# A change to a kernel

A Trainium2 kernel in Tile. Each change is traced through the code before it is run; then its result is given, and at the end why.

## The reference

~~~python
import jax, jax.numpy as jnp
from jax import lax
import numpy as np
D_MODEL = 1024
BATCH = 1
SEQ = 512
DEPTH = 1
CHUNK = 64
D_RNN = 1280
RNN_HEADS = 20
RNN_HEAD_DIM = D_RNN // RNN_HEADS
CONV_WIDTH = 4
LRU_C = 8.0
D_SGU = 1024
SGU_GROUPS = 8
SGU_GROUP_DIM = D_SGU // SGU_GROUPS
SGU_BLOCK = 128
N_BRANCH = 2
D_FF = 4 * D_MODEL
D_IN = 2 * D_RNN + 2 * D_SGU + N_BRANCH * D_MODEL
EPS = 1e-6
kernel_name = "hybrid_rglru_sgu_gated_encoder"
def rmsnorm(x, g):
    xf = x.astype(jnp.float32)
    y = xf * lax.rsqrt(jnp.mean(xf * xf, axis=-1, keepdims=True) + EPS)
    return (y * g.astype(jnp.float32)).astype(x.dtype)
def layernorm(x, g, b):
    xf = x.astype(jnp.float32)
    mu = jnp.mean(xf, axis=-1, keepdims=True)
    xc = xf - mu
    y = xc * lax.rsqrt(jnp.mean(xc * xc, axis=-1, keepdims=True) + EPS)
    return (y * g.astype(jnp.float32) + b.astype(jnp.float32)).astype(x.dtype)
def causal_depthwise_conv(x, w, b):
    s = x.shape[1]
    xp = jnp.pad(x, ((0, 0), (CONV_WIDTH - 1, 0), (0, 0)))
    y = b
    for k in range(CONV_WIDTH):
        y = y + xp[:, k:k + s, :] * w[k]
    return y
def rg_lru(x, w_a, b_a, w_x, b_x, lam):
    bsz, s, _ = x.shape
    xh = x.reshape(bsz, s, RNN_HEADS, RNN_HEAD_DIM)
    r = jax.nn.sigmoid(jnp.einsum('bshi,hij->bshj', xh, w_a) + b_a).reshape(bsz, s, D_RNN)
    i = jax.nn.sigmoid(jnp.einsum('bshi,hij->bshj', xh, w_x) + b_x).reshape(bsz, s, D_RNN)
    log_a = (-LRU_C * r.astype(jnp.float32)) * jax.nn.softplus(-lam.astype(jnp.float32))
    a = jnp.exp(log_a)
    norm = jnp.sqrt(-jnp.expm1(2.0 * log_a))
    u = norm * (i * x).astype(jnp.float32)
    def combine(left, right):
        a_l, b_l = left
        a_r, b_r = right
        return a_l * a_r, a_r * b_l + b_r
    _, h = lax.associative_scan(combine, (a, u), axis=1)
    return h.astype(x.dtype)
def spatial_gating(u, v, w_s, b_s, ln_g, ln_b):
    bsz, s, _ = u.shape
    nblk = s // SGU_BLOCK
    v = layernorm(v, ln_g, ln_b)
    vb = v.reshape(bsz, nblk, SGU_BLOCK, SGU_GROUPS, SGU_GROUP_DIM)
    chunk_id = jnp.arange(SGU_BLOCK) // CHUNK
    mask = (chunk_id[:, None] >= chunk_id[None, :]).astype(w_s.dtype)
    mixed = jnp.einsum('gts,bnsgc->bntgc', w_s * mask, vb)
    mixed = mixed + jnp.transpose(b_s)[None, None, :, :, None]
    return u * mixed.reshape(bsz, s, D_SGU)
def hybrid_layer(x, norm_mix_g, w_in, conv_w, conv_b, lru_w_a, lru_b_a, lru_w_x, lru_b_x,
                 lru_lambda, sgu_ln_g, sgu_ln_b, sgu_w_s, sgu_b_s, w_branch_a, w_branch_b,
                 w_out, norm_ffn_g, w_up, w_down):
    h = rmsnorm(x, norm_mix_g)
    proj = jnp.einsum('bsd,de->bse', h, w_in)
    cuts = np.cumsum([D_RNN, D_RNN, D_SGU, D_SGU, D_MODEL])
    x_rnn, g_rnn, u, v, gate_a, gate_b = jnp.split(proj, cuts, axis=-1)
    xr = causal_depthwise_conv(x_rnn, conv_w, conv_b)
    ya = rg_lru(xr, lru_w_a, lru_b_a, lru_w_x, lru_b_x, lru_lambda) * jax.nn.gelu(g_rnn)
    ya = jnp.einsum('bsr,rd->bsd', ya, w_branch_a)
    yb = spatial_gating(jax.nn.gelu(u), jax.nn.gelu(v), sgu_w_s, sgu_b_s, sgu_ln_g, sgu_ln_b)
    yb = jnp.einsum('bsc,cd->bsd', yb, w_branch_b)
    merged = jax.nn.sigmoid(gate_a) * ya + jax.nn.sigmoid(gate_b) * yb
    x = x + jnp.einsum('bsd,de->bse', merged, w_out)
    h2 = rmsnorm(x, norm_ffn_g)
    f = jnp.square(jax.nn.relu(jnp.einsum('bsd,df->bsf', h2, w_up)))
    return x + jnp.einsum('bsf,fd->bsd', f, w_down)
def setup_inputs(seed: int = 0) -> dict:
    key = jax.random.key(seed)
    ks = jax.random.split(key, 24)
    f32 = jnp.float32
    def nrm(k, shape, scale):
        return jax.random.normal(k, shape, f32) * scale
    a_c = jax.random.uniform(ks[7], (DEPTH, D_RNN), f32, 0.9, 0.999)
    a0 = a_c ** (1.0 / LRU_C)
    lru_lambda = jnp.log(a0) - jnp.log1p(-a0)
    return {
        "x": nrm(ks[0], (BATCH, SEQ, D_MODEL), 1.0),
        "norm_mix_g": 1.0 + nrm(ks[1], (DEPTH, D_MODEL), 0.02),
        "w_in": nrm(ks[2], (DEPTH, D_MODEL, D_IN), D_MODEL ** -0.5),
        "conv_w": nrm(ks[3], (DEPTH, CONV_WIDTH, D_RNN), CONV_WIDTH ** -0.5),
        "conv_b": nrm(ks[4], (DEPTH, D_RNN), 0.02),
        "lru_w_a": nrm(ks[5], (DEPTH, RNN_HEADS, RNN_HEAD_DIM, RNN_HEAD_DIM), RNN_HEAD_DIM ** -0.5),
        "lru_b_a": nrm(ks[6], (DEPTH, RNN_HEADS, RNN_HEAD_DIM), 0.02),
        "lru_w_x": nrm(ks[8], (DEPTH, RNN_HEADS, RNN_HEAD_DIM, RNN_HEAD_DIM), RNN_HEAD_DIM ** -0.5),
        "lru_b_x": nrm(ks[9], (DEPTH, RNN_HEADS, RNN_HEAD_DIM), 0.02),
        "lru_lambda": lru_lambda,
        "sgu_ln_g": 1.0 + nrm(ks[10], (DEPTH, D_SGU), 0.02),
        "sgu_ln_b": nrm(ks[11], (DEPTH, D_SGU), 0.02),
        "sgu_w_s": nrm(ks[12], (DEPTH, SGU_GROUPS, SGU_BLOCK, SGU_BLOCK), SGU_BLOCK ** -0.5),
        "sgu_b_s": 1.0 + nrm(ks[13], (DEPTH, SGU_GROUPS, SGU_BLOCK), 0.02),
        "w_branch_a": nrm(ks[14], (DEPTH, D_RNN, D_MODEL), D_RNN ** -0.5),
        "w_branch_b": nrm(ks[15], (DEPTH, D_SGU, D_MODEL), D_SGU ** -0.5),
        "w_out": nrm(ks[16], (DEPTH, D_MODEL, D_MODEL), D_MODEL ** -0.5),
        "norm_ffn_g": 1.0 + nrm(ks[17], (DEPTH, D_MODEL), 0.02),
        "w_up": nrm(ks[18], (DEPTH, D_MODEL, D_FF), D_MODEL ** -0.5),
        "w_down": nrm(ks[19], (DEPTH, D_FF, D_MODEL), D_FF ** -0.5),
        "final_norm_g": 1.0 + nrm(ks[20], (D_MODEL,), 0.02),
    }
def reference(x, norm_mix_g, w_in, conv_w, conv_b, lru_w_a, lru_b_a, lru_w_x, lru_b_x,
              lru_lambda, sgu_ln_g, sgu_ln_b, sgu_w_s, sgu_b_s, w_branch_a, w_branch_b,
              w_out, norm_ffn_g, w_up, w_down, final_norm_g):
    for l in range(DEPTH):
        x = hybrid_layer(x, norm_mix_g[l], w_in[l], conv_w[l], conv_b[l], lru_w_a[l], lru_b_a[l],
                         lru_w_x[l], lru_b_x[l], lru_lambda[l], sgu_ln_g[l], sgu_ln_b[l],
                         sgu_w_s[l], sgu_b_s[l], w_branch_a[l], w_branch_b[l], w_out[l],
                         norm_ffn_g[l], w_up[l], w_down[l])
    return rmsnorm(x, final_norm_g)
_first_inputs = setup_inputs
def setup_inputs(seed=0):
    import zlib
    import numpy as np
    out = dict(_first_inputs(seed))
    spreads = {}
    factors = {'norm_mix_g': 3.885,
     'lru_b_a': 60.502,
     'lru_b_x': 51.103,
     'sgu_ln_g': 36.175,
     'sgu_ln_b': 33.39,
     'sgu_b_s': 29.128,
     'norm_ffn_g': 14.147,
     'final_norm_g': 8.813,
     'conv_b': 7.129}
    for name, (base, spread) in spreads.items():
        noise = np.random.default_rng([zlib.crc32(name.encode()), seed]).standard_normal(out[name].shape)
        drawn = base * np.exp(spread * noise) if base else spread * noise
        out[name] = __import__('jax').numpy.asarray(drawn.astype(out[name].dtype))
    for name, factor in factors.items():
        out[name] = (out[name] * factor).astype(out[name].dtype)
    return out
_narrow_inputs = setup_inputs
def setup_inputs(seed=0):
    out = dict(_narrow_inputs(seed))
    wider = {'conv_b': 3.97,
     'lru_b_a': 4.02,
     'lru_b_x': 4.13,
     'sgu_ln_g': 4.03,
     'sgu_ln_b': 4.03,
     'sgu_b_s': 4.01,
     'final_norm_g': 3.35}
    for name, times in wider.items():
        mean = out[name].mean()
        out[name] = (mean + times * (out[name] - mean)).astype(out[name].dtype)
    return out
_drawn_inputs = setup_inputs
def setup_inputs(seed=0):
    import zlib
    import numpy as np
    out = dict(_drawn_inputs(seed))
    spreads = {}
    factors = {}
    for name, (base, spread) in spreads.items():
        noise = np.random.default_rng([zlib.crc32(name.encode()), seed]).standard_normal(out[name].shape)
        drawn = base * np.exp(spread * noise) if base else spread * noise
        out[name] = __import__('jax').numpy.asarray(drawn.astype(out[name].dtype))
    for name, factor in factors.items():
        out[name] = (out[name] * factor).astype(out[name].dtype)
    return out
~~~

## The kernel

This version passes the check below.

~~~python
from contextlib import ExitStack
import numpy as np
import concourse.bass as bass
import concourse.tile as tile
from concourse import mybir
from concourse.masks import make_identity
from concourse._compat import with_exitstack
F32 = mybir.dt.float32
F32R = mybir.dt.float32r
AF = mybir.ActivationFunctionType
ALU = mybir.AluOpType
P = 128
T = 512
D = 1024
KT = D // P
R = 1280
RT = R // P
NB = T // P
G = 8
FF = 4096
NCH = 4
FT = FF // NCH // P
EPS = 1e-6
UB = 8
WARM = 10
ORDER = (
    "gb0 x0 gb1 g0 gb2 x1 gb3 g1 gb4 x2 bb0 g2 bb1 x3 gb5 g3 bb2 x4 gb6 g4 bb3 x5 gb7 g5 bb4 x6 ga0 g6 "
    "bb5 x7 ga1 g7 bb6 x8 ga2 g8 bb7 x9 ga3 g9 ga4 ga5 ga6 ga7 ba0 ba1 ba2 ba3 ba4 ba5 ba6 ba7"
)
ORDER = [(s[:-1], int(s[-1])) for s in ORDER.split()]
C_GMIX = 0
C_GFFN = C_GMIX + KT
C_CW = C_GFFN + KT
C_CB = C_CW + 4 * RT
C_BA = C_CB + RT
C_BX = C_BA + RT
C_LAM = C_BX + RT
C_BS = C_LAM + RT
NPAR = C_BS + G
PRODUCTS = ("p1", "p2", "p5", "p6", "p3", "p7", "p4")
HK = KT // 2
HT = T // 2
AHEAD = 120
def mlp_steps():
    steps = [("up", 0, j) for j in range(FT)]
    for c in range(NCH):
        more = [("up", c + 1, j) for j in range(FT)] if c + 1 < NCH else []
        for q in PRODUCTS:
            steps.append(("dn", c, q))
            steps += more[:1]
            more = more[1:]
        steps += more
    return steps
@with_exitstack
def trunk(ctx: ExitStack, tc: tile.TileContext, xT, wall, wdn, lruw, wsT, par, ln, out):
    nc = tc.nc
    n_units = wall.shape[0]
    const = ctx.enter_context(tc.tile_pool(name="const", bufs=1))
    wp = ctx.enter_context(tc.tile_pool(name="wp", bufs=3))
    ps_stack = ExitStack()
    ps = ps_stack.enter_context(tc.tile_pool(name="ps", bufs=8, space=bass.MemoryType.PSUM, reuse_waits="tile"))
    x_stack, t_stack = ExitStack(), ExitStack()
    xp = x_stack.enter_context(tc.tile_pool(name="xp", bufs=24, side="right", reuse_waits="tile"))
    tp = t_stack.enter_context(tc.tile_pool(name="tp", bufs=52, reuse_waits="tile"))
    def t2(name, dt=F32, shape=None):
        return tp.tile(shape or [P, T], dt, tag="t2", name=name)
    def tx(name, dt=F32):
        return xp.tile([P, T], dt, tag="tx", name=name)
    def psum(name):
        return ps.tile([P, T], F32, tag="ps", name=name)
    par_sb = const.tile([P, NPAR], F32, name="par_sb")
    def pc(i):
        return par_sb[:, i : i + 1]
    ones = const.tile([P, P], F32, name="ones")
    nc.vector.memset(ones, 1.0 / D)
    warm = psum("warm")
    for _ in range(WARM):
        nc.tensor.matmul(warm[:, 0:P], ones, ones, start=True, stop=True)
    eps_t = const.tile([P, 1], F32, name="eps_t")
    nc.vector.memset(eps_t, EPS)
    first_table = const.tile([P, 1], F32, name="first_table")
    nc.scalar.activation(first_table, eps_t, AF.Sqrt)
    def split(src, hi, lo, scale=None):
        if scale is None:
            nc.scalar.activation(hi, src, AF.Copy)
            nc.vector.tensor_tensor(out=lo, in0=src, in1=hi.bitcast(F32), op=ALU.subtract)
        else:
            nc.scalar.activation(hi, src, AF.Copy, scale=scale)
            nc.vector.scalar_tensor_tensor(
                out=lo, in0=src, scalar=scale, in1=hi.bitcast(F32), op0=ALU.mult, op1=ALU.subtract
            )
    def parts(name, src, scale=None, shape=None, new=None):
        if new is None:
            hi, lo = t2(f"{name}h", F32R, shape), t2(f"{name}l", F32R, shape)
        else:
            hi, lo = new(f"{name}h", F32R), new(f"{name}l", F32R)
        split(src, hi, lo, scale)
        return hi, lo
    now = [0]
    due = {}
    mp = [None]
    def later(n, fn):
        due.setdefault(now[0] + n, []).append(fn)
    def tick():
        now[0] += 1
        for fn in due.pop(now[0], []):
            fn()
    n_first = n_units - NCH * FT
    items = [("u", u) for u in range(n_first)]
    steps = mlp_steps()
    for s in steps:
        if s[0] == "up":
            items.append(("u", n_first + s[1] * FT + s[2]))
        else:
            items += [("d", s[1], s[2], h) for h in range(2)]
    raws, ready, summed = {}, {}, set()
    dn_raw = {}
    pos = [0]
    def load_item(n, pieces=1):
        if n >= len(items) or items[n][0] != "u" or n in raws:
            return
        u = items[n][1]
        raws[n] = wp.tile([P, UB * P], F32, tag="wraw", name=f"wraw{u}")
        w = UB * P // pieces
        for i in range(pieces):
            nc.sync.dma_start(out=raws[n][:, i * w : (i + 1) * w], in_=wall[u][:, i * w : (i + 1) * w])
    def load_down(c, j):
        if c >= NCH:
            return
        q, h = ("b11", "b21", "b12", "b22")[j // 2], j % 2
        t = dn_raw[c, q, h] = mp[0].tile([P, 2 * T], F32, tag="raw", name=f"raw{c}{q}{h}", bufs=8)
        nc.sync.dma_start(out=t, in_=wdn[c, j])
    def sum_item(n):
        if n >= len(items) or items[n][0] != "d" or n in summed:
            return
        summed.add(n)
        _, c, q, h = items[n]
        terms = {
            "p5": ("b12", "b12", "b11"), "p6": ("b12", "b22", "b12"), "p7": ("b11", "b12", "b11"), "p4": ("b21", "b21", "b12")
        }.get(q)
        if terms:
            out_, in0, in1 = (dn_raw[c, x, h] for x in terms)
            nc.vector.tensor_tensor(out=out_, in0=in0, in1=in1, op=ALU.subtract)
    def by_dma(n):
        kind = items[n][0]
        return n >= n_first and (kind == "u" or (items[n][1] == NCH - 1 and items[n][2] in ("p2", "p6", "p3", "p4")))
    def split_item(n, pieces=1):
        if n >= len(items) or n in ready:
            return
        hi = wp.tile([P, UB * P], F32R, tag="whi", name=f"whi{n}", bufs=4)
        lo = wp.tile([P, UB * P], F32R, tag="wlo", name=f"wlo{n}", bufs=4)
        if items[n][0] == "u":
            src = raws.pop(n)
        else:
            _, c, q, h = items[n]
            sum_item(n)
            src = dn_raw[c, {"p1": "b11", "p2": "b21", "p5": "b12", "p6": "b12", "p3": "b22", "p7": "b11", "p4": "b21"}[q], h]
        if by_dma(n):
            nc.scalar.activation(hi, src, AF.Copy)
            nc.scalar.activation(lo, hi.bitcast(F32), AF.Copy, scale=-1.0)
            nc.gpsimd.dma_start(out=lo, in_=src, accum_op=ALU.add)
        else:
            w = UB * P // pieces
            for i in range(pieces):
                sl = slice(i * w, (i + 1) * w)
                split(src[:, sl], hi[:, sl], lo[:, sl])
        ready[n] = (hi, lo)
    def item():
        n = pos[0]
        pos[0] += 1
        ready.pop(n - 1, None)
        ahead = 3 if n < n_first - 1 else 4
        for i in range(ahead):
            split_item(n + i)
        for i in range(ahead, ahead + 2):
            sum_item(n + i)
        for i in range(ahead, 6):
            load_item(n + i)
        return ready[n]
    block = [UB, None]
    def blocks(n=1):
        if block[0] == UB:
            block[:] = [0, item()]
        sl = slice(block[0] * P, (block[0] + n) * P)
        block[0] += n
        return block[1][0][:, sl], block[1][1][:, sl]
    def mm3(acc, lhs, rhs, start, stop):
        nc.tensor.matmul(acc, lhs[0], rhs[0], start=start, stop=False)
        nc.tensor.matmul(acc, lhs[0], rhs[1], start=False, stop=False)
        nc.tensor.matmul(acc, lhs[1], rhs[0], start=False, stop=stop)
    def col_tile(name, mov):
        acc = psum(name)
        n = len(mov)
        for k in range(n):
            mm3(acc, blocks(), mov[k], k == 0, k == n - 1)
        return acc
    xts = [t2(f"xt{k}") for k in range(KT)]
    def load_x(k):
        nc.sync.dma_start(out=xts[k], in_=xT[k])
    nc.sync.dma_start(out=par_sb, in_=par)
    load_x(0)
    load_item(0, 2)
    load_x(1)
    load_x(2)
    load_item(1)
    load_x(3)
    load_x(4)
    load_item(2)
    for k in range(5, KT):
        load_x(k)
    xg = [None] * KT
    ssq = t2("ssq")
    def x_in(k):
        xg[k] = parts(f"xg{k}", xts[k], pc(C_GMIX + k), new=tx)
    def x_sq(k):
        if k == 0:
            nc.gpsimd.tensor_tensor(out=ssq, in0=xts[k], in1=xts[k], op=ALU.mult)
        else:
            sq = t2(f"sq{k}")
            nc.scalar.activation(sq, xts[k], AF.Square)
            nc.gpsimd.tensor_tensor(out=ssq, in0=ssq, in1=sq, op=ALU.add)
    with tc.manual_schedule():
        x_in(0)
        split_item(0, 2)
    r_tok = const.tile([P, NB], F32, name="r_tok")
    r_b = const.tile([P, T], F32, name="r_b")
    def rms_in():
        ms_t = psum("ms_t")
        for b in range(NB):
            nc.tensor.matmul(
                ms_t[:, 2 * b : 2 * b + 2], ssq[:, b * P : (b + 1) * P], ones[:, 0:2], start=True, stop=True
            )
        ms_b = psum("ms_b")
        nc.tensor.matmul(ms_b, ones, ssq, start=True, stop=True)
        nc.scalar.activation(
            r_tok, ms_t[:, 0 : 2 * NB].rearrange("p (b c) -> p b c", c=2)[:, :, 0], AF.Sqrt, bias=eps_t
        )
        nc.scalar.activation(r_b, ms_b, AF.Sqrt, bias=eps_t)
        nc.vector.reciprocal(r_tok, r_tok)
        nc.vector.reciprocal(r_b, r_b)
    def tok_half(name, h, mid=None):
        acc = [psum(f"{name}{h}_{b}") for b in range(NB)]
        for k in range(KT):
            if mid is not None:
                mid(k)
            w = blocks(4)
            for i, (wi, xi) in enumerate(((0, 0), (1, 0), (0, 1))):
                for b in range(NB):
                    nc.tensor.matmul(
                        acc[b], xg[k][xi][:, b * P : (b + 1) * P], w[wi],
                        start=k == 0 and i == 0, stop=k == KT - 1 and i == 2,
                    )
            if k % 2:
                tick()
        return acc
    def first(k):
        if k + 1 < KT:
            x_in(k + 1)
        if k < 6:
            x_sq(k)
        if k == 4:
            x_sq(6)
            x_sq(7)
        if k == KT - 1:
            rms_in()
    v_t = [[t2(f"v{b}_{h}") for h in range(2)] for b in range(NB)]
    u_t = [[tx(f"u{b}_{h}") for h in range(2)] for b in range(NB)]
    stats = const.tile([P, NB, 2, 6], F32, name="stats")
    mv = const.tile([P, NB, 2], F32, name="mv")
    rstd = const.tile([P, NB], F32, name="rstd")
    def v_out(h, acc):
        for b in range(NB):
            nc.scalar.activation(v_t[b][h], acc[b], AF.Gelu_apprx_tanh, scale=r_tok[:, b : b + 1])
            nc.vector.bn_stats(out=stats[:, b, h, :], in_=v_t[b][h])
    def v_stats():
        for b in range(NB):
            nc.vector.bn_aggr(out=mv[:, b, :], in_=stats[:, b, :, :].rearrange("p a c -> p (a c)"))
        nc.scalar.activation(rstd, mv[:, :, 1], AF.Sqrt, bias=eps_t)
        nc.vector.reciprocal(rstd, rstd)
    def u_out(h, acc):
        for b in range(NB):
            nc.scalar.activation(u_t[b][h], acc[b], AF.Gelu_apprx_tanh, scale=r_tok[:, b : b + 1])
    ln_sb = [[None, None], [None, None]]
    ws = []
    lw = []
    ident = const.tile([P, P], F32, name="ident")
    def side_loads():
        for i in range(2):
            for h in range(2):
                t = ln_sb[i][h] = t2(f"ln{i}_{h}")
                nc.scalar.dma_start(out=t, in_=ln[i : i + 1, h * T : (h + 1) * T].partition_broadcast(P))
        make_identity(nc, ident)
    def ws_in(i):
        raw = t2(f"wsr{i}")
        nc.scalar.dma_start(out=raw, in_=wsT[:, i * T : (i + 1) * T])
        nc.gpsimd.memset(raw.rearrange("p (g t) -> p g t", t=P)[64:128, :, 0:64], 0.0)
        later(1, lambda: ws.append(parts(f"ws{i}", raw)))
    def lw_in(i):
        raw = t2(f"lwr{i}")
        nc.scalar.dma_start(out=raw, in_=lruw[:, i * T : (i + 1) * T])
        later(1, lambda: lw.append(parts(f"lw{i}", raw)))
    def lru_block(j, n):
        s = (j % 2) * 2 + n
        return tuple(a[:, s * P : (s + 1) * P] for a in lw[j // 2])
    sp = const.tile([P, RT], F32, name="sp")
    ea = const.tile([P, RT], F32, name="ea")
    q = const.tile([P, RT], F32, name="q")
    q2 = const.tile([P, RT], F32, name="q2")
    cneg = const.tile([P, RT], F32, name="cneg")
    cpos = const.tile([P, RT], F32, name="cpos")
    def decay():
        lam = wp.tile([P, RT], F32, tag="wraw", name="lam")
        nc.sync.dma_start(out=lam, in_=par[:, C_LAM : C_LAM + RT])
        nc.scalar.activation(ea, lam, AF.Abs)
        nc.scalar.activation(ea, ea, AF.Exp, scale=-1.0)
        nc.vector.tensor_scalar(out=q, in0=ea, scalar1=2.0, scalar2=None, op0=ALU.add)
        nc.vector.reciprocal(q, q)
        nc.vector.tensor_tensor(out=q, in0=q, in1=ea, op=ALU.mult)
        nc.vector.tensor_tensor(out=q2, in0=q, in1=q, op=ALU.mult)
        nc.vector.memset(sp, 1.0 / 17.0)
        for n in range(15, 0, -2):
            nc.vector.tensor_tensor(out=sp, in0=sp, in1=q2, op=ALU.mult)
            nc.vector.tensor_scalar(out=sp, in0=sp, scalar1=1.0 / n, scalar2=None, op0=ALU.add)
        nc.vector.tensor_tensor(out=sp, in0=sp, in1=q, op=ALU.mult)
        nc.vector.tensor_scalar(out=q, in0=lam, scalar1=-1.0, scalar2=0.0, op0=ALU.mult, op1=ALU.max)
        nc.vector.scalar_tensor_tensor(out=sp, in0=sp, scalar=2.0, in1=q, op0=ALU.mult, op1=ALU.add)
        nc.vector.tensor_scalar(out=cneg, in0=sp, scalar1=-8.0, scalar2=None, op0=ALU.mult)
        nc.vector.tensor_scalar(out=cpos, in0=sp, scalar1=8.0, scalar2=None, op0=ALU.mult)
    vn = {}
    def norm_v(g):
        h, c0 = divmod(g * P, T)
        t = t2(f"vn{g}", F32, [P, NB, P])
        for b in range(NB):
            nc.vector.tensor_scalar(
                out=t[:, b, :], in0=v_t[b][h][:, c0 : c0 + P], scalar1=mv[:, b, 0:1], scalar2=rstd[:, b : b + 1],
                op0=ALU.subtract, op1=ALU.mult,
            )
        gl, bl = (ln_sb[i][h][:, c0 : c0 + P].unsqueeze(1).broadcast_to([P, NB, P]) for i in range(2))
        nc.vector.tensor_tensor(out=t, in0=t, in1=gl, op=ALU.mult)
        nc.vector.tensor_tensor(out=t, in0=t, in1=bl, op=ALU.add)
        vn[g] = parts(f"vn{g}", t, None, [P, NB, P])
    yb = [None] * G
    def mix(g):
        h, c0 = divmod(g * P, T)
        wg = tuple(a[:, (g % 4) * P : (g % 4 + 1) * P] for a in ws[g // 4])
        acc = psum(f"mix{g}")
        mm3(acc, wg, vn.pop(g), True, True)
        ybt = t2(f"ybt{g}", F32, [P, NB, P])
        for b in range(NB):
            nc.vector.scalar_tensor_tensor(
                out=ybt[:, b, :], in0=acc[:, b * P : (b + 1) * P], scalar=pc(C_BS + g),
                in1=u_t[b][h][:, c0 : c0 + P], op0=ALU.add, op1=ALU.mult,
            )
        def turn():
            tr = psum(f"ybT{g}")
            for b in range(NB):
                nc.tensor.transpose(tr[:, b * P : (b + 1) * P], ybt[:, b, :], ident)
            yb[g] = parts(f"yb{g}", tr)
        later(2, turn)
    acc = tok_half("v", 0, first)
    v_out(0, acc)
    later(1, side_loads)
    later(2, decay)
    later(3, lambda: ws_in(0))
    acc = tok_half("v", 1)
    v_out(1, acc)
    v_stats()
    for g in range(G):
        later(1 + g - g // 4, lambda g=g: norm_v(g))
    later(1, lambda: ws_in(1))
    later(5, lambda: lw_in(0))
    acc = tok_half("u", 0)
    u_out(0, acc)
    acc = tok_half("u", 1)
    u_out(1, acc)
    for g in range(G):
        later(1 + g, lambda g=g: mix(g))
    h_t, ya = [None] * RT, [None] * RT
    def x_out(j, acc):
        xrp = tp.tile([P, T + 4], F32, tag="xrp", name=f"xrp{j}", bufs=2)
        nc.gpsimd.memset(xrp[:, 0:4], 0.0)
        nc.vector.tensor_tensor(out=xrp[:, 4:], in0=acc, in1=r_b, op=ALU.mult)
        xr = t2(f"xr{j}")
        nc.vector.tensor_scalar(
            out=xr, in0=xrp[:, 1 : 1 + T], scalar1=pc(C_CW + j), scalar2=pc(C_CB + j), op0=ALU.mult, op1=ALU.add
        )
        for k in range(1, 4):
            nc.vector.scalar_tensor_tensor(
                out=xr, in0=xrp[:, 1 + k : 1 + k + T], scalar=pc(C_CW + k * RT + j), in1=xr, op0=ALU.mult, op1=ALU.add
            )
        ya_, yb_ = t2(f"xra{j}", F32R), t2(f"xrb{j}", F32R)
        lo_h, hi_h = slice(0, 64), slice(64, P)
        nc.scalar.activation(ya_[lo_h], xr[lo_h], AF.Copy)
        nc.scalar.activation(yb_[hi_h], xr[hi_h], AF.Copy)
        nc.vector.tensor_tensor(out=ya_[hi_h], in0=xr[lo_h], in1=ya_[lo_h].bitcast(F32), op=ALU.subtract)
        nc.vector.tensor_tensor(out=yb_[lo_h], in0=xr[hi_h], in1=yb_[hi_h].bitcast(F32), op=ALU.subtract)
        xs = (ya_, yb_)
        if j % 2 == 0 and j + 2 < RT:
            lw_in(j // 2 + 1)
        later(4, lambda: lru_gates(j, xr, xs))
    def lru_gates(j, xr, xs):
        acc = [psum(f"gate{j}_{n}") for n in range(2)]
        for n in range(2):
            w = lru_block(j, n)
            nc.tensor.matmul(acc[n], w[0], xs[n], start=True, stop=False)
            nc.tensor.matmul(acc[n], w[1], xs[n], start=False, stop=True)
        rg, ig = t2(f"rg{j}"), t2(f"ig{j}")
        lo_h, hi_h = slice(0, 64), slice(64, P)
        for dst, n, src, o, c in (
            (rg, 0, lo_h, lo_h, C_BA), (rg, 1, hi_h, hi_h, C_BA), (ig, 0, hi_h, lo_h, C_BX), (ig, 1, lo_h, hi_h, C_BX)
        ):
            nc.scalar.activation(dst[o], acc[n][src], AF.Sigmoid, bias=par_sb[o, c + j : c + j + 1])
        a, s, w = t2(f"a{j}"), t2(f"s{j}"), t2(f"w{j}")
        nc.scalar.activation(a, rg, AF.Exp, scale=cneg[:, j : j + 1])
        nc.scalar.activation(s, rg, AF.Tanh, scale=cpos[:, j : j + 1])
        nc.scalar.activation(w, a, AF.Square)
        nc.gpsimd.tensor_tensor(out=ig, in0=ig, in1=xr, op=ALU.mult)
        later(1, lambda: lru_norm(j, ig, a, s, w))
    def lru_norm(j, ig, a, s, w):
        nc.vector.scalar_tensor_tensor(out=w, in0=w, scalar=1.0, in1=s, op0=ALU.add, op1=ALU.mult)
        nc.scalar.activation(w, w, AF.Sqrt)
        later(1, lambda: lru_scan(j, ig, a, w))
    def lru_scan(j, ig, a, w):
        nc.vector.tensor_tensor(out=w, in0=w, in1=ig, op=ALU.mult)
        h_t[j] = t2(f"h{j}")
        nc.vector.tensor_tensor_scan(out=h_t[j], data0=a, data1=w, initial=0.0, op0=ALU.mult, op1=ALU.add)
    def g_out(j, acc):
        gr = t2(f"gr{j}")
        nc.vector.tensor_tensor(out=gr, in0=acc, in1=r_b, op=ALU.mult)
        nc.scalar.activation(gr, gr, AF.Gelu_apprx_tanh)
        def prod():
            nc.vector.tensor_tensor(out=gr, in0=gr, in1=h_t[j], op=ALU.mult)
            ya[j] = parts(f"ya{j}", gr)
        later(5, prod)
    sig = {}
    mg = [None] * KT
    def gate_out(kind, j, acc):
        gs = sig[kind, j] = t2(f"{kind}s{j}")
        nc.vector.tensor_tensor(out=gs, in0=acc, in1=r_b, op=ALU.mult)
        nc.scalar.activation(gs, gs, AF.Sigmoid)
    def branch_b_out(j, acc):
        gs = sig["gb", j]
        nc.vector.tensor_tensor(out=gs, in0=acc, in1=gs, op=ALU.mult)
    def branch_a_out(j, acc):
        gs = sig["ga", j]
        nc.vector.tensor_tensor(out=gs, in0=acc, in1=gs, op=ALU.mult)
        nc.vector.tensor_tensor(out=gs, in0=gs, in1=sig["gb", j], op=ALU.add)
        mg[j] = parts(f"mg{j}", gs)
    for kind, j in ORDER:
        acc = col_tile(f"{kind}{j}", {"bb": yb, "ba": ya}.get(kind, xg))
        if kind == "x":
            x_out(j, acc)
        elif kind == "g":
            g_out(j, acc)
        elif kind == "bb":
            branch_b_out(j, acc)
        elif kind == "ba":
            branch_a_out(j, acc)
        else:
            gate_out(kind, j, acc)
        tick()
    x_stack.close()
    x2p = ctx.enter_context(tc.tile_pool(name="x2p", bufs=24, side="right", reuse_waits="tile"))
    def t2x(name, dt=F32):
        return x2p.tile([P, T], dt, tag="t2x", name=name)
    x2, x2g = [], []
    ssq2 = t2("ssq2")
    for j in range(KT):
        xt = t2x(f"xres{j}")
        nc.scalar.dma_start(out=xt, in_=xT[j])
        acc = col_tile(f"o{j}", mg)
        nc.vector.tensor_tensor(out=xt, in0=acc, in1=xt, op=ALU.add)
        x2g.append(parts(f"x2{j}", xt, pc(C_GFFN + j), new=t2x))
        x2.append(xt)
        if j == 0:
            nc.scalar.activation(ssq2, xt, AF.Square)
        else:
            sq = t2(f"sqb{j}")
            nc.scalar.activation(sq, xt, AF.Square)
            nc.gpsimd.tensor_tensor(out=ssq2, in0=ssq2, in1=sq, op=ALU.add)
        tick()
    r2_b = const.tile([P, T], F32, name="r2_b")
    def rms_ffn():
        ms2 = pe.tile([P, T], F32, tag="e", name="ms2")
        nc.tensor.matmul(ms2, ones, ssq2, start=True, stop=True)
        nc.scalar.activation(r2_b, ms2, AF.Sqrt, bias=eps_t)
        nc.vector.reciprocal(r2_b, r2_b)
    later(1, rms_ffn)
    xk = [[None, None] for _ in range(NB)]
    def turn_x2(b, h):
        tr = pe.tile([P, T], F32, tag="e", name=f"x2T{b}_{h}")
        for i in range(HK):
            nc.tensor.transpose(tr[:, i * P : (i + 1) * P], x2[h * HK + i][:, b * P : (b + 1) * P], ident)
        xk[b][h] = mp[0].tile([P, T], F32, tag="xk", name=f"xk{b}_{h}", bufs=2 * NB)
        nc.scalar.activation(xk[b][h], tr, AF.Copy)
    made = [0] * NCH
    def up_out(c, j, name, acc):
        a = a_[c]
        made[c] += 1
        kh, kk = divmod(j, HK)
        if kk == 0:
            t = mp[0].tile([P, 2, HK, HT], F32, tag="fa", name=name, bufs=4)
            a[f"a1{kh + 1}"], a[f"a2{kh + 1}"] = t[:, 0], t[:, 1]
            a[kh] = t
        t = a[kh][:, :, kk, :]
        nc.vector.scalar_tensor_tensor(
            out=t, in0=acc.rearrange("p (a t) -> p a t", a=2), scalar=0.0,
            in1=r2_b.rearrange("p (a t) -> p a t", a=2), op0=ALU.max, op1=ALU.mult,
        )
        nc.scalar.activation(t, t, AF.Square)
    def up(c, j):
        acc = pu.tile([P, T], F32, tag="up", name=f"up{c}_{j}")
        for k in range(KT):
            mm3(acc, blocks(), x2g[k], k == 0, k == KT - 1)
        if c == 0:
            later(1, lambda: up_out(c, j, f"f{c}_{j}", acc))
            later(1, lambda: turn_x2(*divmod(j, 2)))
        else:
            up_out(c, j, f"f{c}_{j}", acc)
        load_down(*divmod(c * FT + j, FT))
        tick()
    def factor(c, q):
        a = a_[c]
        if q in ("p5", "p6"):
            a["s" + q[1]] = mp[0].tile([P, HK, HT], F32, tag="fs", name=f"s{c}{q}", bufs=2)
        for out_, in0, in1, op in {
            "p5": [("s5", "a21", "a22", ALU.add)],
            "p6": [("s6", "s5", "a11", ALU.subtract)],
            "p3": [("a12", "a12", "s6", ALU.subtract)],
            "p7": [("a11", "a11", "a21", ALU.subtract)],
        }.get(q, []):
            nc.vector.tensor_tensor(out=a[out_], in0=a[in0], in1=a[in1], op=op)
        src = a[{"p1": "a11", "p2": "a12", "p5": "s5", "p6": "s6", "p3": "a12", "p7": "a11", "p4": "a22"}[q]]
        hi, lo = (mp[0].tile([P, HK, HT], F32R, tag=f"f{x}", name=f"f{x}{c}{q}", bufs=2) for x in "hl")
        split(src, hi, lo)
        return hi, lo
    fac, bank = {}, {}
    def ahead_of(i):
        for s in steps[i + 1 :]:
            if s[0] == "dn":
                c, q = s[1:]
                if (c, q) not in fac and made[c] >= (HK if q == "p1" else FT):
                    fac[c, q] = factor(c, q)
                return
    def down(i, c, q, done):
        if (c, q) not in fac:
            fac[c, q] = factor(c, q)
        k = {"p1": "d", "p6": "d", "p7": "d", "p4": "d", "p2": "e", "p5": "e", "p3": "e"}[q]
        first = q in ("p1", "p2", "p5")
        if first:
            bank[k] = [(pd if k == "d" else pe).tile([P, T], F32, tag=k, name=f"{q}{c}_{j}") for j in range(2)]
        w = [item(), None]
        fh, fl = fac.pop((c, q))
        def mm(j, h):
            for kk in range(2 * h, 2 * h + 2):
                lhs = tuple(x[:, kk, j * P : (j + 1) * P] for x in (fh, fl))
                rhs = tuple(x[:, (kk - 2 * h) * T : (kk - 2 * h + 1) * T] for x in w[h])
                for n, (li, ri) in enumerate(((0, 0), (0, 1), (1, 0))):
                    nc.tensor.matmul(
                        bank[k][j], lhs[li], rhs[ri], start=first and kk == 0 and n == 0,
                        stop=kk == HK - 1 and n == 2, skip_group_check=True,
                    )
        mm(0, 0)
        mm(1, 0)
        w[1] = item()
        mm(0, 1)
        mm(1, 1)
        ahead_of(i)
        th, nh = {"p1": (0, 0), "p2": (0, 0), "p5": (1, 1), "p6": (0, 1), "p3": (0, 1), "p7": (1, 1), "p4": (1, 0)}[q]
        for j in range(2):
            x = xk[2 * th + j][nh]
            with tc.high_priority(offset=AHEAD):
                nc.vector.tensor_tensor(out=x, in0=bank[k][j], in1=x, op=ALU.add)
        done(q)
    gfin = [None]
    s3 = const.tile([P, NB, 2], F32, name="s3")
    r3 = const.tile([P, NB], F32, name="r3")
    def square(b, h):
        sq = mp[0].tile([P, T], F32, tag="fs", name=f"sqc{b}_{h}", bufs=2)
        nc.scalar.activation(sq, xk[b][h], AF.Square, accum_out=s3[:, b, h : h + 1])
    def finish(b):
        nc.vector.tensor_tensor(out=r3[:, b : b + 1], in0=s3[:, b, 0:1], in1=s3[:, b, 1:2], op=ALU.add)
        nc.scalar.activation(r3[:, b : b + 1], r3[:, b : b + 1], AF.Sqrt, bias=eps_t, scale=1.0 / D)
        nc.vector.reciprocal(r3[:, b : b + 1], r3[:, b : b + 1])
        for h in range(2):
            o = mp[0].tile([P, T], F32, tag="fa", name=f"o{b}_{h}", bufs=4)
            nc.vector.scalar_tensor_tensor(
                out=o, in0=xk[b][h], scalar=r3[:, b : b + 1], in1=gfin[0][:, h * T : (h + 1) * T],
                op0=ALU.mult, op1=ALU.mult,
            )
            (nc.sync, nc.scalar)[h].dma_start(out=out[b * P : (b + 1) * P, h * T : (h + 1) * T], in_=o)
    def last(q):
        for b, h in {"p2": [(0, 0), (1, 0)], "p3": [(0, 1), (1, 1)], "p7": [(2, 1), (3, 1)], "p4": [(2, 0), (3, 0)]}.get(q, []):
            square(b, h)
        for b in {"p3": (0, 1), "p4": (2, 3)}.get(q, ()):
            finish(b)
    t_stack.close()
    ps_stack.close()
    pd = ctx.enter_context(tc.tile_pool(name="pd", bufs=2, space=bass.MemoryType.PSUM, reuse_waits="tile"))
    pe = ctx.enter_context(tc.tile_pool(name="pe", bufs=4, space=bass.MemoryType.PSUM, reuse_waits="tile"))
    pu = ctx.enter_context(tc.tile_pool(name="pu", bufs=2, space=bass.MemoryType.PSUM, reuse_waits="tile"))
    mp[0] = ctx.enter_context(tc.tile_pool(name="mp", bufs=1, reuse_waits="tile"))
    gfin[0] = mp[0].tile([P, D], F32, tag="gfin", name="gfin")
    nc.scalar.dma_start(out=gfin[0], in_=ln[2:3, :].partition_broadcast(P))
    a_ = [{} for _ in range(NCH)]
    for i, step in enumerate(steps):
        if step[0] == "up":
            up(*step[1:])
            ahead_of(i)
        else:
            down(i, *step[1:], last if step[1] == NCH - 1 else lambda q: None)
    assert pos[0] == len(items) and block[0] == UB
def _blocks(w, cols):
    k = w.shape[0] // P
    return [w[i * P : (i + 1) * P, c : c + P] for c in cols for i in range(k)]
def _layout(i):
    w_in, w_a, w_b, w_o, w_up, w_dn = (
        np.asarray(i[n])[0] for n in ("w_in", "w_branch_a", "w_branch_b", "w_out", "w_up", "w_down")
    )
    o_g, o_u, o_v, o_ga, o_gb = R, 2 * R, 2 * R + D, 2 * R + 2 * D, 2 * R + 3 * D
    bl = []
    for o in (o_v, o_u):
        for h in range(2):
            for k in range(KT):
                bl += [w_in[k * P : (k + 1) * P, o + h * T + c * P : o + h * T + (c + 1) * P] for c in range(4)]
    srcs = {"x": (w_in, 0), "g": (w_in, o_g), "ga": (w_in, o_ga), "gb": (w_in, o_gb), "bb": (w_b, 0), "ba": (w_a, 0)}
    for kind, j in ORDER:
        w, o = srcs[kind]
        bl += _blocks(w, [o + j * P])
    bl += _blocks(w_o, range(0, D, P))
    bl += _blocks(w_up, range(0, FF, P))
    wall = np.stack(bl).reshape(-1, UB, P, P).transpose(0, 2, 1, 3).reshape(-1, P, UB * P)
    wdn = w_dn.reshape(NCH, 2, 2, 2, P, 2, T).transpose(0, 1, 5, 2, 4, 3, 6).reshape(NCH, 2, 2, 2, P, 2 * T)
    wdn = wdn.transpose(0, 2, 1, 3, 4, 5).reshape(NCH, 8, P, 2 * T)
    lruw = np.zeros((P, 2 * RT, P), np.float32)
    for n, name in enumerate(("lru_w_a", "lru_w_x")):
        w = np.asarray(i[name])[0]
        for j in range(RT):
            for s in (slice(0, 64), slice(64, P)):
                lruw[s, 2 * j, n * 64 : n * 64 + 64] = w[2 * j]
                lruw[s, 2 * j + 1, 64 - n * 64 : P - n * 64] = w[2 * j + 1]
    def cols(a):
        return np.asarray(a).reshape(-1, P).T
    par = np.concatenate(
        [
            cols(i["norm_mix_g"]), cols(i["norm_ffn_g"]), cols(i["conv_w"]),
            cols(i["conv_b"]), cols(i["lru_b_a"]), cols(i["lru_b_x"]), cols(i["lru_lambda"]), cols(i["sgu_b_s"]),
        ],
        axis=1,
    )
    return {
        "xT": np.asarray(i["x"])[0].T.reshape(KT, P, T),
        "wall": wall,
        "wdn": wdn,
        "lruw": lruw.reshape(P, -1),
        "wsT": np.asarray(i["sgu_w_s"])[0].transpose(2, 0, 1).reshape(P, -1),
        "par": par,
        "ln": np.concatenate([np.asarray(i["sgu_ln_g"]), np.asarray(i["sgu_ln_b"]), np.asarray(i["final_norm_g"])[None]], axis=0),
    }
def kernel(**inputs):
    import concourse.bacc as bacc
    from concourse.bass_utils import run_bass_kernel_spmd
    nc = bacc.Bacc("TRN2", target_bir_lowering=False, num_devices=1)
    arrays, args = {}, []
    for name, a in _layout(inputs).items():
        a = np.ascontiguousarray(a)
        arrays[f"in_{name}"] = a
        args.append(nc.dram_tensor(f"in_{name}", a.shape, mybir.dt.from_np(a.dtype), kind="ExternalInput").ap())
    args.append(nc.dram_tensor("out_y", (T, D), F32, kind="ExternalOutput").ap())
    with tile.TileContext(nc, schedule_with_timeline_sim=True) as tc:
        trunk(tc, *args)
    r = run_bass_kernel_spmd(nc, [arrays], core_ids=[0])
    return np.asarray(r.results[0]["out_y"])[None]
~~~

## The check

Each version is built for the chip and then run in the instruction-level simulator with its race detector on. The run must end, and the outputs must be finite and agree with the reference within bounds. A version can fail by a data race, a semaphore race, a deadlock, NaN or inf, wrong values, a read of memory that it has not written, or a refusal by the build. The simulator fills memory that was never written with NaN and refuses most reads of bytes that still belong to an earlier tile. Tile gives a tile its slot at its first write; tiles of one tag take their slots in the order in which the code first writes them, while other ready work may be reordered; a deadlock over slots is found when the kernel is built.

## Change 1, to the kernel above

~~~diff
--- before.py
+++ after.py
@@ -45,10 +45,15 @@
     steps = [("up", 0, j) for j in range(FT)]
     for c in range(NCH):
         more = [("up", c + 1, j) for j in range(FT)] if c + 1 < NCH else []
-        for q in PRODUCTS:
+        order = PRODUCTS if c + 1 < NCH else ("p2", "p1") + PRODUCTS[2:]
+        for q in order:
+            if c + 2 == NCH and q == "p4":
+                steps += more
+                more = []
             steps.append(("dn", c, q))
-            steps += more[:1]
-            more = more[1:]
+            n = 2 if c + 2 == NCH and q == "p3" else 1
+            steps += more[:n]
+            more = more[n:]
         steps += more
     return steps
 @with_exitstack
@@ -59,6 +64,9 @@
     wp = ctx.enter_context(tc.tile_pool(name="wp", bufs=3))
     ps_stack = ExitStack()
     ps = ps_stack.enter_context(tc.tile_pool(name="ps", bufs=8, space=bass.MemoryType.PSUM, reuse_waits="tile"))
+    padp = ctx.enter_context(tc.tile_pool(name="padp", bufs=1, side="right"))
+    pad = padp.tile([P, 8], F32, name="pad")
+    nc.vector.memset(pad, 0.0)
     x_stack, t_stack = ExitStack(), ExitStack()
     xp = x_stack.enter_context(tc.tile_pool(name="xp", bufs=24, side="right", reuse_waits="tile"))
     tp = t_stack.enter_context(tc.tile_pool(name="tp", bufs=52, reuse_waits="tile"))
@@ -172,8 +180,9 @@
         ahead = 3 if n < n_first - 1 else 4
         for i in range(ahead):
             split_item(n + i)
-        for i in range(ahead, ahead + 2):
-            sum_item(n + i)
+        for i in range(ahead, 9):
+            if i < ahead + 2 or items[min(n + i, len(items) - 1)][2:3] == ("p5",):
+                sum_item(n + i)
         for i in range(ahead, 6):
             load_item(n + i)
         return ready[n]
~~~

### Trace

1. Hunks in order.
 - `mlp_steps`: chunk 3 runs p2 before p1. Chunk 2 puts two ups after p3 and the leftover ups before p4. This permutes `items`, and with it the traced order of tags `whi`/`wlo`, `fs` and `fh`/`fl`.
 - `padp`: a right-side SBUF pool with `pad` [128, 8] F32, written by one Vector memset.
 - `item`: the `sum_item` lookahead reaches n+8 for p5 items. It touches raw tiles b12 (in place) and b11.

2. Step list by hand. FT = 4096/4/128 = 8.
 - Chunks 0 and 1 are unchanged: seven ups follow the seven products and the eighth comes last.
 - Chunk 2: p1 U0, p2 U1, p5 U2, p6 U3, p3 U4 U5, p7 U6, then `steps += more` gives U7, then p4. That is 1+1+1+1+2+1+1 = 8 ups, and nothing follows p4.
 - Chunk 3: p2 p1 p5 p6 p3 p7 p4.
 - Both `items` and the main loop come from this one function. U0 to U7 keep their order, so `wall` indices still match, and `pos[0] == len(items)` holds.

3. Can the longer lookahead reach a `dn_raw` key before `load_down` creates it? b11 is j = 0, 1 and b12 is j = 4, 5, each made at the end of `up(c, j)`.
 - Chunk 0: U0..U7 are items 0..7, p1 8, 9, U 10, p2 11, 12, U 13, p5 14, 15. Item 14 is first summed at n = 6, at the start of up(0,6), after up(0,5) has loaded j = 5. Item 15 is summed at n = 7.
 - Chunk 1, with p7(0) at a, a+1: U5 a+2, p4 a+3, a+4, U6 a+5, U7 a+6, p1 a+7, a+8, U a+9, p2 a+10, a+11, U a+12, p5 a+13, a+14. The sums fall at a+5 and a+6, both after U5. Chunk 2 is the same.
 - Chunk 3: p7(2) a, a+1, U6 a+2, U7 a+3, p4 a+4, a+5, p2 a+6, a+7, p1 a+8, a+9, p5 a+10, a+11. The sums fall at a+2 and a+3, after U5 at a-1.
 Every key exists. The slice `[2:3]` of a "u" item is `()`, and `min` bounds the index.

4. Does the early p5 sum spoil a value? It computes b12 = b12 - b11. Until p6, b12 is read only by p5; p1 reads b11 and p2 reads b21. The p6 sum is traced later, and `summed` stops a second subtraction. The operands are fp32 SBUF tiles on the Vector engine. Values survive.

5. Can slots of `raw` (bufs=8) form a cycle? Chunk 2 frees b22 (two slots) at the p3 splits, b11 (two) at the p7 splits, and b12 and b21 (four) only at the p4 sums and splits.
 - Chunk 3's j = 0..3 therefore fit after p7(2), which covers b21 for the p2 that now comes first.
 - j = 4, 5 need p4(2). Its splits (items a+4, a+5) are traced at n = a+1 and, in the first loop, at n = a+2; the p5(3) sum follows in the later loop at n = a+2.
 - p4(2) reads no chunk 3 raw tile. Its `whi` slots need only p7(2)'s matmuls. The graph stays acyclic.

6. Factors and banks for the swapped pair.
 - p2(3) needs `made[3] >= 8`; U7 precedes p4(2), and up_out runs at once for c > 0, so a12 is written in full before `ahead_of` in down p4(2) asks for it. p1 then takes a11, before p7 overwrites it.
 - p2 opens fresh `e` tiles and p1 fresh `d` tiles. p5 opens new `e`, and p6 continues `d` from p1. `first` gives start=True on each. Pools of 4 and 2 hold them once p3(2) and p4(2) have been added out.
 - `fs`: the two squares now come before s5 and s6 of chunk 3. Chunk 2's s5 and s6 are finished by then, and a square frees its slot after one activation.

7. `padp`: 32 bytes on the right, opened before `xp`, so closing `xp` and opening `x2p` remain last-in, first-out.
 - First phase: tp 106496 + xrp 4128 + xp 49152 + wraw 12288 + whi/wlo 32768 = 204832. const is 416+512+512+2048+2048+192+384 for par, ones, ident, r_b, r2_b, stats and the six decay tiles, plus seven small ones at 32 = 6336. The total is 211168, with pad 211200.
 - The Trainium skill gives about 208 KiB = 212992 usable. It fits by 1792 bytes.
 - In the MLP phase `mp` holds raw 32, xk 16, fa 32, fs 8, fh/fl 16 and gfin 4 KiB = 108 KiB. That replaces tp and xrp (108 KiB + 32 bytes), so the sum is no larger.

8. What else relies on p1 preceding p2? `down` ends with `x = xk[2*th+j][nh]`, `x += bank`, then `done(q)`. Both p1 and p2 map to (th, nh) = (0, 0), so both add into xk[0][0] and xk[1][0]. Addition commutes, so the swapped order leaves the tiles right at the end. But for chunk 3 `done` is `last`, whose table says `"p2": [(0, 0), (1, 0)]` and calls `square(b, h)`.

9. Does a later line redo that square? `square` writes `accum_out=s3[:, b, h : h + 1]` from xk at that moment. In the new order:
 - down p2(3): xk[0][0] += P2, then square(0,0) and square(1,0) are traced.
 - down p1(3): xk[0][0] += P1, then `last("p1")`, which finds no entry in either table.
 - `last("p3")` squares (0,1) and (1,1) only, then calls `finish(0)` and `finish(1)`.
 So s3[:, 0, 0] and s3[:, 1, 0] lack chunk 3's P1. Tile's dependency tracking keeps the P1 add behind the earlier square's read (write after read), `high_priority` included; the stale sum is fixed by program order.

10. Size of the error. P1(3) contracts HK·128 = 512 of 4096 hidden rows, about 1/8 of the update's variance in that half row, hence about 1/16 of the full row's sum of squares. `norm_ffn_g` is scaled by about 14, so the squared-relu branch dominates the residual. r3 would be about 3% too large for rows 0 to 255, and both column halves are multiplied by it in `finish`. The split hi/lo arithmetic of this kernel targets far smaller errors. All values stay finite.

11. Weighing: keys, slots, banks, factors and space close. The stale square after p2 occurs on every schedule, since the trace order itself places it before the P1 add. The forecast is finite output with the first 256 rows mis-scaled by a few percent, outside any fp32-like bound; a loose bound is the only way past.

Verdict before the run: it gives wrong values (chance of passing: 5 in 100).

### Result

The version gave wrong values.

~~~text
output 0 (1, 512, 1024): relative error 2.278e-02 (under 2e-2 is asked for); farthest at (0, 254, 103): 38.324371337890625 for 36.25181579589844
~~~

## Trying a fix

Steps 8 and 9 found this fault. The message's farthest element, row 254, lies in block 1, one of the two whose first-half square is taken before P1 of chunk 3; 38.32 for 36.25 is about 5.7% high, as a too small sum of squares gives. The square must follow p1.

~~~diff
--- before.py
+++ after.py
@@ -600,5 +600,5 @@
             (nc.sync, nc.scalar)[h].dma_start(out=out[b * P : (b + 1) * P, h * T : (h + 1) * T], in_=o)
     def last(q):
-        for b, h in {"p2": [(0, 0), (1, 0)], "p3": [(0, 1), (1, 1)], "p7": [(2, 1), (3, 1)], "p4": [(2, 0), (3, 0)]}.get(q, []):
+        for b, h in {"p1": [(0, 0), (1, 0)], "p3": [(0, 1), (1, 1)], "p7": [(2, 1), (3, 1)], "p4": [(2, 0), (3, 0)]}.get(q, []):
             square(b, h)
         for b in {"p3": (0, 1), "p4": (2, 3)}.get(q, ()):
~~~

In chunk 3, p1 is now the last product added into xk[0][0] and xk[1][0], so s3[:, 0, 0] and s3[:, 1, 0] take the finished sums before `last("p3")` calls finish. The other entries hold: p3 closes (0, 1), p7 closes (2, 1) and p4 closes (2, 0). The squares still precede the s5 and s6 of chunk 3 or share their `fs` slots in a nearby order. The remaining risk is a slot wait around that tag or a fault hidden by the wrong values. Chance of passing: 91 in 100.

The patched version passed the check.

The run confirms that squaring after p1 mends the output; the patched version was not run on a chip. It cures the fault and keeps the reordering; the squares now wait for p1's add. Of the forecast's two alternatives for the `fs` tag, the first, "still precede the s5 and s6 of chunk 3", does not hold for s5, which leaves the second, a nearby order: in `down` for p1, `ahead_of(i)` traces s5 before `done(q)` traces the squares; s6 follows. `pad` and the longer lookahead passed only together with the rest.

## Why change 1 failed

The rule is that a one-time sum over an accumulator must follow its final add in program order. It comes from the code: Tile keeps the order of the square's read and the add that it is given. In the original kernel the `"p2"` entry was right because p1 ran before p2. A chip running the failing order would be harmed too.

The trace in hindsight. The forecast was right, with the right cause; the deciding steps 8 and 9 hold, and the patched version bears them out. Step 10's "about 3% too large for rows 0 to 255" fits: 1/sqrt(15/16) is about 1.033, and 3.3% over half the rows is about 2.3e-2 overall. That share is an estimate, which takes the eight 512-row blocks of hidden rows to contribute alike. Step 7 counts the two `xrp` tiles at 2064 bytes each, without the 32-byte padding it gives the decay tiles; with it the margin would be 1760 bytes instead of 1792. The bound of 2e-2 was not printed beforehand and was only narrowly exceeded; step 11's "a loose bound is the only way past" was a real doubt. The orders, slots and space of steps 3, 5, 6 and 7 stopped neither build nor run.

To carry over. When a change reorders accumulating products, check every callback or table keyed on the product that used to come last, and confirm that a reduction of the accumulator still follows its final add.
